# A change to a kernel

A Trainium2 kernel in raw Bass. Each change is traced through the code before it is run; then its result is given, and at the end why.

## The inputs

From the reference program:

~~~python
D_MODEL = 1024
BATCH = 1
SEQ = 256
DEPTH = 1
N_MOD = 6
EPS = 1e-6
GM_CHUNK = 128
GM_HEAD = 128
GM_GROUPS = D_MODEL // GM_HEAD
GM_WIDTH = GM_GROUPS * GM_HEAD
SSM_INNER = 2 * D_MODEL
SSM_HEAD_DIM = 64
SSM_HEADS = SSM_INNER // SSM_HEAD_DIM
SSM_GROUPS = 8
SSM_STATE = 128
SSM_CONV = 4
SSM_CHUNK = 128
CONV_DIM = SSM_INNER + 2 * SSM_GROUPS * SSM_STATE
D_FF = 4 * D_MODEL
IN_SIZES = (GM_WIDTH, GM_WIDTH, SSM_INNER, CONV_DIM, SSM_HEADS, D_MODEL, D_MODEL)
IN_WIDTH = sum(IN_SIZES)
MOBA_HEAD_DIM = 64
MOBA_HEADS = (D_MODEL // 2) // MOBA_HEAD_DIM
MOBA_WIDTH = MOBA_HEADS * MOBA_HEAD_DIM
MOBA_BLOCK = 256
MOBA_TOPK = 3
Q_BLOCK = 128
GLA_HEADS = 4
GLA_VAL_DIM = (D_MODEL // 2) // GLA_HEADS
GLA_KEY_DIM = GLA_VAL_DIM // 2
GLA_VWIDTH = GLA_HEADS * GLA_VAL_DIM
GLA_KWIDTH = GLA_HEADS * GLA_KEY_DIM
GLA_GATE_RANK = 16
GLA_GATE_TAU = 16.0
GLA_CHUNK = 64
MIX_WIDTH = MOBA_WIDTH + GLA_VWIDTH
D_FF_2 = 256 * ((8 * D_MODEL // 3 + 255) // 256)
CONV_WIDTH = 3
def setup_inputs(seed=0):
    out = dict(first_inputs(seed))
    for name, value in second_inputs(seed + 1).items():
        if name != "x":
            out[name + "_2"] = value
    return out
def setup_inputs(seed=0):
    import zlib
    import numpy as np
    out = dict(_drawn_inputs(seed))
    spreads = {}
    factors = {'gm_norm_w': 8.0,
     'gm_bs': 3.605,
     'conv_b': 8.0,
     'd_skip': 5.008,
     'ssm_norm_w': 4.883,
     'attn_norm_g_2': 3.033,
     'b_gate_2': 2.853,
     'gla_norm_g_2': 6.55,
     'ffn_norm_g_2': 3.97,
     'conv_b_2': 4.075,
     'final_norm_g_2': 2.848}
    for name, (base, spread) in spreads.items():
        noise = np.random.default_rng([zlib.crc32(name.encode()), seed]).standard_normal(out[name].shape)
        drawn = base * np.exp(spread * noise) if base else spread * noise
        out[name] = jnp.asarray(drawn.astype(out[name].dtype))
    for name, factor in factors.items():
        out[name] = (out[name] * factor).astype(out[name].dtype)
    return out
~~~

## The kernel

This version passes the check below. Parts that the changes do not touch are left out, as marked.

~~~python
from contextlib import ExitStack, contextmanager
import concourse.bass as bass
from concourse import mybir
ALU = mybir.AluOpType
ACT = mybir.ActivationFunctionType
AX_X = mybir.AxisListType.X
F32 = mybir.dt.float32
F32R = mybir.dt.float32r
U32 = mybir.dt.uint32
P = 128
T = 256
TT = T // P
D = 1024
KT = D // P
EPS = 1e-6
NT = 4
SLOTS = 4
GROUPS_SGU = 8
HEADS = 32
SSD_GROUPS = 8
# ... lines 21 to 36 left out
GROUP, _g = {}, 0
for _name, _c, _n in STAGES:
    GROUP[_name] = _g
    _g += _c * _n
MOD_FIRST = 4
# ... lines 42 to 45 left out
EVAC_XBC, EVAC_ZG, EVAC_FF1, EVAC_IN2, EVAC_UP = 4, 12, 20, 28, 34
# ... lines 47 to 49 left out
def landed_group(g):
    if g < GROUP["zg"]:
        return RAW_FIRST + g
    if g < GROUP["gm"]:
        return RAW_FIRST + GROUP["zg"] + 2 * (g - GROUP["zg"])
    return RAW_FIRST + 8 + g
class Steps:
# ... lines 57 to 63 left out
    def loop(self, trips, per):
        start = self.n
        with self.eng.Fori(0, trips) as i:
            self.base, self.n = i * per + start, 0
            yield i
            assert self.n == per, self.n
        self.base, self.n = 0, start + trips * per
def spread(ap, axis, n):
    ap = ap.unsqueeze(axis)
    shape = list(ap.shape)
    shape[axis] = n
    return ap.broadcast_to(shape)
def two_blocks(nc, panels, x_t, cols_d, square_d, ws_t, bs_rows, wdt_d, wglr_d, wgu_d, rope_d, levels_d, neg_d, out):
    with ExitStack() as ctx:
        def at(name, kb, shape, dt=F32):
            return nc.alloc_sbuf_tensor_at(name, [P] + shape, dt, offset=16896 + int(kb * 1024))
        def sem(name):
            return ctx.enter_context(nc.semaphore(name))
# ... lines 82 to 86 left out
        act_hi = at("act_hi", 56, [KT, T], F32R)
        act_lo = at("act_lo", 64, [KT, T], F32R)
        xbc = at("xbc", 72, [32, T])
        zg = at("zg", 104, [32, T])
# ... lines 91 to 103 stand in the diff
        c_in = at("c_in", 172, [HPG, P])
        state = at("state", 174, [T])
        xw = at("xw", 175, [T])
        b_tok = at("b_tok", 201, [P])
        cbm = at("cbm", 201.5, [2, P])
        tmp_a = at("tmp_a", 160, [KT, T])
        tmp_b = at("tmp_b", 168, [KT, T])
# ... lines 111 to 140 left out
        ones = at("ones", 180.25, [P])
        avg_d = at("avg_d", 180.75, [P])
        avg_g = at("avg_g", 181.25, [P])
# ... lines 144 to 146 left out
        eps = at("eps", 182.625, [1])
        zero8 = at("zero8", 182.6875, [8])
        wst = at("wst", 183, [GROUPS_SGU, P])
        bs_sb = at("bs_sb", 187, [GROUPS_SGU, P])
# ... lines 151 to 160 left out
        dts = at("dts", 194.5, [8, TT, HEADS])
# ... lines 162 to 166 left out
        small = at("small", 204.5, [96])
# ... lines 168 to 170 left out
        upto, after, ident, turn = (square[:, i, :] for i in range(4))
        proj_ps = ctx.enter_context(nc.psum_tensor("proj_ps", [P, 2, NT * T], F32))
        aux = ctx.enter_context(nc.psum_tensor("aux", [P, 4, 512], F32))
# ... lines 174 to 176 left out
        taken = sem("taken")
        used = sem("used")
        evac_act = sem("evac_act")
        evac_dve = sem("evac_dve")
        names = {
            "SP or GpSimd or ACT loads": "cols_in x_in early_in sgu_in late_in",
            "an engine's own steps": "act_step dve_step pool_step",
            "memsets and first conversions": "ready padded c_ready wdt_hi_ok wdt_ok ws_masked exp_a_ok",
            "modulation": "spare_used mod_mm mod_done",
            "RMS norms": "sq_done ms_mm rt_done rs_done nrm_t nrm_hi nrm_lo sqw_done rs_mm ratio_ok res_ok",
            "SGU": "v_ss v_rt v_ready sgu_mm sgu_y sgu_hi sgu_done",
            "dt": "dt_mm dt_abs dt_exp dt_u dt_ln dt_ok wend_mm wend_ok",
# ... lines 189 to 195 stand in the diff
                   "og_mm og_ok og_sq og_ms og_rt gla_f gla_h gla_ok",
            "MoBA": "turn_mm turn_read rope_ok sc_mm max_ok exp_ok p_ok pt_mm pt_ok ym_mm ym_h ym_ok",
            "second MLP": "fpadded fc_pool fc_done fc_silu glu_f glu_h glu_ok",
            "result": "fin_ok stored",
            "a register's wait was carried (read by nobody)": "settled",
        }
        S = {n: sem(n) for line in names.values() for n in line.split()}
        def col(name, k=0, n=1):
            return cols[:, COL[name] + k:COL[name] + k + n]
        def col_at(name, k):
            return cols[:, bass.ds(k + COL[name], 1)]
# ... lines 207 to 229 left out
        def settle(eng):
            eng.sem_inc(S["settled"], 1)
        def flat(ap):
            return ap.rearrange("p a b -> p (a b)")
        @block.gpsimd
        def _(pool):
            step = Steps(pool, S["pool_step"])
# ... lines 237 to 251 left out
            def chunk_taps(c, name, taps):
                for at_col, where, width in ((0, name + "_w", NT * taps), (16, name + "_b", NT)):
                    src = cols[:, bass.ds(c * width + COL[where], width)] if not isinstance(c, int) else col(where, c * width, width)
                    settle(pool)
                    last = nc.gpsimd.tensor_copy(taps_sb[:, at_col:at_col + width], src)
# ... lines 257 to 272 left out
            def ssd_side(g, par):
                pool.wait_ge(S["y_ok"], g + 1)
# ... lines 275 to 277 left out
                nc.gpsimd.tensor_copy(stg[:, par, 3:4], xbc[:, bass.ds(g + 24, 1), :]).then_inc(S["stg_ok"], 1)
                for c in range(2):
# ... lines 280 to 283 left out
                    nc.gpsimd.tensor_tensor(out=a_upto[:, c], in0=spread(dts[:, 1, c, bass.ds(g * HPG, HPG)], 2, P),
                                            in1=spread(upto, 1, HPG), op=ALU.mult).then_inc(S["upto_ok"], 1)
                pool.wait_ge(S["xdt_ok"], g + 1)
                settle(pool)
                nc.gpsimd.tensor_tensor(out=xw[:].rearrange("p (h d) -> p h d", h=HPG),
                                        in0=xdt[:, 0].rearrange("p (h d) -> p h d", h=HPG),
                                        in1=spread(dts[:, 2, 0, bass.ds(g * HPG, HPG)], 2, 64),
                                        op=ALU.mult).then_inc(S["xw_ok"], 1)
                pool.wait_ge(S["ecum_ok"], g + 2)
                nc.gpsimd.tensor_tensor(out=c_in[:], in0=c_in[:], in1=spread(stg[:, par, 3, P:T], 1, HPG),
                                        op=ALU.mult).then_inc(S["cin_ok"], 1)
# ... lines 295 to 305 stand in the diff
                halves = lambda ap: ap.rearrange("p (n m) -> p n m", m=2 * m)
                pool.wait_ge(S["lev_e"], e + 1)
                if e >= 2:
# ... lines 309 to 313 left out
            def fconv_chunk(c, par):
                pool.wait_ge(evac_act, EVAC_UP + c + 1)
# ... lines 316 to 326 left out
        def _(act):
            def split_hi(g, s, rg=None):
                rg = landed_group(g) if rg is None else rg
                act.wait_ge(landed[s], rg * 16 + 16)
                need(act, used, g * SLOTS + (s + 1 - SLOTS))
                nc.scalar.copy(w_hi[:, s, :], raw[:, s, :]).then_inc(hi_done, 1)
            def split_all(g, rg=None):
                for s in range(SLOTS):
                    split_hi(g, s, rg)
            def evac(dst, g, par, func=ACT.Copy):
                act.wait_ge(used, g * SLOTS + SLOTS)
                if not isinstance(g, int):
                    settle(act)
                src = proj_ps[:, par].rearrange("p (n t) -> p n t", n=dst.shape[1])
                if func == ACT.Copy:
                    return nc.scalar.copy(dst, src).then_inc(evac_act, 1)
                return nc.scalar.activation(dst, src, func).then_inc(evac_act, 1)
# ... lines 344 to 355 left out
            def norm_hi(a, shift, beside):
                for k in range(KT):
                    act.wait_ge(S["nrm_t"], KT * a + k + 1)
                    nc.scalar.activation(act_hi[:, k], tmp_a[:, k], ACT.Identity, bias=shift(k)).then_inc(S["nrm_hi"], 1)
# ... lines 360 to 363 left out
            nc.scalar.activation(silu_c[:], col("c", 0, 8), ACT.Silu).then_inc(S["c_ready"], 1)
            nc.scalar.activation(exp_a[:], col("a_log", 0, HEADS), ACT.Exp).then_inc(S["exp_a_ok"], 1)
# ... lines 366 to 371 left out
            nc.scalar.copy(wdt_hi[:], wdt[:]).then_inc(S["wdt_hi_ok"], 1)
            norm_hi(0, lambda k: modc[:, k:k + 1], lambda k: split_hi(0, k // 2) if k % 2 else None)
            for j in range(2):
                split_all(GROUP["v"] + j + 1)
                evac(v_sb[:, :, 512 * j:512 * j + 512], GROUP["v"] + j, j, ACT.Gelu_apprx_tanh)
            act.wait_ge(evac_act, 2)
            for t in range(TT):
                nc.scalar.activation(flat(tmp_b[:, 4 * t:4 * t + 4]), v_sb[:, t], ACT.Square,
# ... lines 380 to 392 stand in the diff
                dst = xbc[:, 4 * c:4 * c + 4] if fixed else xbc[:, bass.ds(c * NT, NT), :]
                settle(act)
                nc.scalar.activation(dst, conv_acc[:, par], ACT.Silu).then_inc(S["xbc_done"], 1)
            def conv_step(c, par, silu=True):
                for s in range(SLOTS):
# ... lines 398 to 403 stand in the diff
            conv_step(1, 1, silu=False)
            with act.Fori(0, 3) as i:
# ... lines 406 to 457 stand in the diff
                act.wait_ge(S["mix_f"], j + 1)
                nc.scalar.copy(act_hi[:, 4 * j:4 * j + 4], zg[:, 16 + 4 * j:20 + 4 * j]).then_inc(S["mix_h"], 1)
            split_all(GROUP["out"] + 1)
# ... lines 461 to 560 left out
            def gate_silu(c, par):
                act.wait_ge(S["fc_done"], c * NT + (NT + NT))
                nc.scalar.activation(fconv_acc[:, par, 0:2], fconv_acc[:, par, 0:2], ACT.Silu).then_inc(S["fc_silu"], 1)
# ... lines 564 to 595 left out
        def _(dve):
            step = Steps(dve, S["dve_step"])
            tt, ts, stt = nc.vector.tensor_tensor, nc.vector.tensor_scalar, nc.vector.scalar_tensor_tensor
            def split_lo(g, s):
                dve.wait_ge(hi_done, g * SLOTS + (s + 1))
                tt(out=w_lo[:, s, :], in0=raw[:, s, :], in1=w_hi[:, s, :].bitcast(F32), op=ALU.subtract).then_inc(taken, 1)
            def split_all(g):
                for s in range(SLOTS):
                    split_lo(g, s)
# ... lines 605 to 615 left out
            def mod_raw_panel(rg, par, s):
                dve.wait_ge(landed[s], rg * 16 + 16)
                mod_panel(raw[:, s], par, s, taken, rg * SLOTS + (s + 1))
            def mod_evac(m):
                dve.wait_ge(S["mod_mm"], m + 1)
                tt(out=modc[:, bass.ds(m * 4, 4)], in0=aux[:, 3, 0:4], in1=cols[:, bass.ds(m * 4 + COL["b_mod"], 4)],
                   op=ALU.add).then_inc(S["mod_done"], 1)
# ... lines 623 to 629 left out
            def norm_apply(a, scale, shift, beside):
                for k in range(KT + 2):
# ... lines 632 to 634 left out
                    if k >= 2:
                        dve.wait_ge(S["nrm_hi"], KT * a + k - 1)
                        stt(out=act_lo[:, k - 2], in0=tmp_a[:, k - 2], scalar=shift(k - 2), in1=act_hi[:, k - 2].bitcast(F32),
                            op0=ALU.add, op1=ALU.subtract).then_inc(S["nrm_lo"], 1)
# ... lines 639 to 646 left out
            def add_residual(j, par, gate=None):
                for nt in range(NT):
                    k = 4 * j + nt
                    src = proj_ps[:, par, nt * T:nt * T + T]
                    if gate is None:
                        last = tt(out=xres[:, k], in0=xres[:, k], in1=src, op=ALU.add)
                    else:
                        last = stt(out=xres[:, k], in0=src, scalar=modc[:, gate + k:gate + k + 1], in1=xres[:, k],
                                   op0=ALU.mult, op1=ALU.add)
                    last.then_inc(S["res_ok"], 1)
            nc.vector.memset(ones[:], 1.0).then_inc(S["ready"], 1)
            nc.vector.memset(avg_d[:], 1.0 / D).then_inc(S["ready"], 1)
            nc.vector.memset(avg_g[:], 1.0 / 256).then_inc(S["ready"], 1)
            nc.vector.memset(avg_v[:], 1.0 / P).then_inc(S["ready"], 1)
# ... lines 661 to 667 stand in the diff
            for s in range(SLOTS):
                mod_raw_panel(0, 0, s)
            for m in range(MOD_SPARE):
                if m == 1:
                    dve.wait_ge(S["mod_mm"], 1)
# ... lines 673 to 678 left out
            dve.wait_ge(S["mod_mm"], 2)
            for s in range(SLOTS):
                mod_raw_panel(1, 1, s)
            dve.wait_ge(S["mod_mm"], MOD_FIRST)
            tt(out=modc[:, 0:16], in0=aux[:, 1, 0:16], in1=col("b_mod", 0, 16), op=ALU.add).then_inc(S["mod_done"], MOD_FIRST)
            dve.wait_ge(S["mod_done"], MOD_FIRST)
            step(ts(out=modc[:, 8:16], in0=modc[:, 8:16], scalar1=1.0, scalar2=None, op0=ALU.add))
            norm_apply(0, lambda k: modc[:, 8 + k:9 + k], lambda k: modc[:, k:k + 1],
# ... lines 687 to 713 stand in the diff
                w = c * (NT * 4) + nt * 4
                step(stt(out=acc, in0=src[:, 1:1 + T], scalar=col_at("conv_w", w + 1), in1=acc, op0=ALU.mult, op1=ALU.add))
                stt(out=acc, in0=src[:, 0:T], scalar=col_at("conv_w", w), in1=acc, op0=ALU.mult,
                    op1=ALU.add).then_inc(S["conv_done"], 1)
            def conv_step(c, par, first=False, last=False):
                for s in range(SLOTS):
                    if not last:
                        split_lo(c + (GROUP["xbc"] + 1), s)
# ... lines 722 to 749 stand in the diff
                   in1=spread(dts[:, 0, :, bass.ds(g * HPG, HPG)], 3, 64), op=ALU.mult).then_inc(S["xdt_ok"], 1)
# ... lines 751 to 806 stand in the diff
                tt(out=ga, in0=ga, in1=gb, op=ALU.add).then_inc(S["mix_f"], 1)
                dve.wait_ge(S["mix_h"], j + 1)
                dve.wait_ge(S["mix_f"], j + 1)
                tt(out=act_lo[:, 4 * j:4 * j + 4], in0=ga, in1=act_hi[:, 4 * j:4 * j + 4].bitcast(F32),
                   op=ALU.subtract).then_inc(S["mix_ok"], 1)
            for j in range(2):
                for s in range(SLOTS - j):
                    split_lo(GROUP["out"] + j + 1, s)
                dve.wait_ge(used, (GROUP["out"] + j + 1) * SLOTS)
# ... lines 816 to 820 left out
            def ff1_step(c, par):
                split_all(c + (GROUP["ff1"] + 1))
                dve.wait_ge(evac_act, c + (EVAC_FF1 + 1))
                tt(out=sq_sb[:, par], in0=relu_sb[:, par], in1=relu_sb[:, par], op=ALU.mult).then_inc(S["sq_ok"], 1)
                dve.wait_ge(S["ffhi_ok"], c + 1)
                tt(out=ff_lo[:, bass.ds(c * NT, NT), :], in0=sq_sb[:, par].rearrange("p (n t) -> p n t", n=NT),
                   in1=ff_hi[:, bass.ds(c * NT, NT), :].bitcast(F32), op=ALU.subtract).then_inc(S["ff_ok"], 1)
# ... lines 828 to 847 left out
            for k in range(KT):
                last = stt(out=xres[:, k], in0=xres[:, k], scalar=col("final_norm_w", k), in1=rs_ps, op0=ALU.mult, op1=ALU.mult)
# ... lines 850 to 1003 left out
        def _(pe):
            mm = nc.tensor.matmul
            def panel(g, s, par, x_hi, x_lo, k0=0, first=False, last=False, rg=None, ks=2, release=1):
                rg = landed_group(g) if rg is None else rg
                pe.wait_ge(taken, rg * SLOTS + (s + 1))
                for nt in range(NT):
                    dst = proj_ps[:, par, nt * T:nt * T + T]
                    for k in range(ks):
                        hi = w_hi[:, s, k * 512 + nt * P:k * 512 + nt * P + P]
                        lo = w_lo[:, s, k * 512 + nt * P:k * 512 + nt * P + P]
                        xh, xl = x_hi[:, k0 + k], x_lo[:, k0 + k]
                        mm(dst, hi, xh, start=first and k == 0 and nt % 2 == 0, stop=False, skip_group_check=True)
                        mm(dst, hi, xl, start=False, stop=False, skip_group_check=True)
                        ins = mm(dst, lo, xh, start=False, stop=last and k == ks - 1, skip_group_check=True)
                ins.then_inc(used, release)
            def chunk(g, par, rg=None, x_ready=None):
                for s in range(SLOTS):
                    if x_ready:
                        pe.wait_ge(x_ready[0], x_ready[1] + 2 * s + 2)
                    panel(g, s, par, act_hi, act_lo, 2 * s, s == 0, s == SLOTS - 1, rg)
            def token_panel(g, s, par):
                pe.wait_ge(taken, landed_group(g) * SLOTS + (s + 1))
                for t in range(TT):
                    dst = proj_ps[:, par, t * 512:t * 512 + 512]
                    for k in range(2):
# ... lines 1029 to 1032 left out
                        ins = mm(dst, xl, wh, start=False, stop=s == SLOTS - 1 and k == 1)
# ... lines 1034 to 1039 left out
            def mean_square(n, j, weighted=False):
                for k in range(4 * j, 4 * j + 4):
                    for w, (sq, done) in enumerate(((tmp_b, "sq_done"), (tmp_a, "sqw_done"))[:1 + weighted]):
                        pe.wait_ge(S[done], (0 if w else KT * n) + k + 1)
                        for t in range(TT):
                            ins = mm(aux[:, 2, w * TT + t:w * TT + t + 1], sq[:, k, t * P:t * P + P], avg_d[:, 0:1],
                                     start=k + w + t == 0, stop=k == KT - 1, skip_group_check=True)
                if j == 1:
                    ins.then_inc(S["ms_mm"], 1)
            def row_of(n):
                pe.wait_ge(S["rs_done"], n + 1)
                mm(aux[:, 3, 0:T], ones[:], flat(diag[:]), start=True, stop=True).then_inc(S["rs_mm"], 1)
            def mod_sum(dst, par):
                for nt in range(NT):
                    ins = mm(dst[:, nt:nt + 1], mod_acc[:, par, nt * P:nt * P + P], ones[:, 0:1], start=True, stop=True)
                ins.then_inc(S["mod_mm"], 1)
            pe.wait_ge(S["ready"], N_READY)
            pe.wait_ge(taken, SLOTS)
# ... lines 1058 to 1062 left out
            pe.wait_ge(S["spare_used"], 2 * SLOTS)
            mod_sum(aux[:, 1, 8:12], 0)
            row_of(0)
            pe.wait_ge(taken, 2 * SLOTS)
# ... lines 1067 to 1075 stand in the diff
                    xh, xl = (a[:, k, t * P:t * P + P] for a in (act_hi, act_lo))
                    dst = aux[:, 0, t * HEADS:t * HEADS + HEADS]
                    mm(dst, xh, wdt_hi[:, k], start=k == 0, stop=False)
# ... lines 1079 to 1092 stand in the diff
            for g in range(GROUPS_SGU):
                for c in range(TT):
                    ins = mm(aux[:, g // 2, (g % 2) * T + c * P:(g % 2) * T + c * P + P], v_sb[:, c, g * P:g * P + P],
# ... lines 1096 to 1106 stand in the diff
                for c in range(2):
                    for pair in range(2):
                        ins = nc.tensor.transpose(aux[:, 0, c * T + pair * P:c * T + pair * P + P], x[:, pair, c * P:c * P + P], ident)
                ins.then_inc(S["t_mm"], 1)
                pe.wait_ge(S["state_ok"], g + 1)
                nc.tensor.transpose(aux[:, 1, T:T + P], b[:, 0:P], ident)
                for c in range(2):
                    ins = mm(aux[:, 1, c * P:c * P + P], b[:, c * P:c * P + P], c_t[:, c * P:c * P + P], start=True, stop=True)
                ins.then_inc(S["cb_mm"], 1)
                for c in range(2):
                    pe.wait_ge(S["upto_ok"], g * 2 + (c + 1))
# ... lines 1118 to 1124 stand in the diff
                mm(aux[:, 0], ones[:], flat(a_upto[:, 1]), start=True, stop=True).then_inc(S["cum_mm"], 1)
                zg_panel(2)
# ... lines 1127 to 1132 stand in the diff
                for h in range(HPG):
                    mm(y(h, 0), xdt[:, 0, 64 * h:64 * h + 64], decay[:, 0, h], start=True, stop=True)
                zg_panel(3)
                pe.wait_ge(S["m_ok"], g * 2 + 2)
                pe.wait_ge(S["state_ok"], g + 2)
                pe.wait_ge(S["cin_ok"], g + 1)
                for h in range(HPG):
# ... lines 1140 to 1165 stand in the diff
                    for s in range(SLOTS):
                        pe.wait_ge(S["yb_ok"], (8 * g + 2 * s) // 4 + 1)
                        panel(GROUP["ssm"] + 2 * j + g, s, j, yb_hi, yb_lo, 8 * g + 2 * s, g == 0 and s == 0, g == 1 and s == 3)
            for j in range(2):
                pe.wait_ge(evac_dve, 3 + j)
# ... lines 1171 to 1178 left out
            with pe.Fori(0, 4) as i:
                for par in range(2):
                    c = i * 2 + par
                    pe.wait_ge(evac_act, c + (EVAC_FF1 - 1))
                    chunk(c + GROUP["ff1"], par, c + landed_group(GROUP["ff1"]), (S["nrm_lo"], KT))
            for j in range(2):
                pe.wait_ge(evac_act, EVAC_FF1 + 7 + j)
# ... lines 1186 to 1200 left out
            for k in range(KT):
# ... lines 1202 to 1204 left out
                ins = mm(dst, wglr_lo[:, k], act_hi[:, k], start=False, stop=k == KT - 1)
# ... lines 1206 to 1368 left out
        "gm_norm_w": tiles(w["gm_norm_w"][0]), "ssm_norm_w": tiles(w["ssm_norm_w"][0]),
        "d_skip": tiles(np.repeat(w["d_skip"][0], 64)), "final_norm_w": tiles(w["final_norm_w"]), "c": tiles(w["c"][0]),
# ... lines 1371 to 1406 left out
~~~

## The check

Each version is built for the chip and then run in the instruction-level simulator with its race detector on. The run must end, and the outputs must be finite and agree with the reference within bounds. A version can fail by a data race, a semaphore race, a deadlock, NaN or inf, wrong values, a read of memory that it has not written, or a refusal by the build. The simulator fills memory that was never written with NaN and refuses most reads of bytes that still belong to an earlier tile.

## Change 1, to the kernel above

~~~diff
--- before.py
+++ after.py
@@ -91,13 +91,16 @@
         u_sb = at("u_sb", 136, [KT, T])
         v_sb = at("v_sb", 144, [TT, D])
         ya_hi = at("ya_hi", 144, [KT, T], F32R)
-        ya_lo = at("ya_lo", 152, [KT, T], F32R)
+        ya_lo = at("ya_lo", 136, [KT, T], F32R)
+        sgu_t = at("sgu_t", 104, [KT, T])
         yb_hi = at("yb_hi", 104, [16, T], F32R)
         yb_lo = at("yb_lo", 88, [16, T], F32R)
-        group_rs = at("group_rs", 136, [8, T])
+        g_diag = at("g_diag", 152, [4, 4, P])
+        g_sq = at("g_sq", 202.5, [2, T])
+        g_stat = at("g_stat", 200.5, [2, SSD_GROUPS, TT])
         conv_acc = at("conv_acc", 152, [2, NT, T])
         conv_in = at("conv_in", 160, [2, NT, T + 3])
-        stg = at("stg", 136, [2, 4, T])
+        stg = at("stg", 152, [2, 4, T])
         a_upto = at("a_upto", 160, [2, HPG, P])
         decay = at("decay", 164, [2, HPG, P])
         xdt = at("xdt", 168, [2, T])
@@ -189,7 +192,7 @@
             "convolution": "conv_pool conv_done xbc_done",
             "SSD": "stg_ok upto_ok xw_ok cin_ok t_mm cb_mm seg_mm cum_mm st_mm y_mm xdt_ok cbm_ok m_ok y_ok "
                    "btok_ok decay_ok ecum_ok state_ok",
-            "gated group norm": "silu_z sig_ok g_ok g2_ok gsum_mm grt_ok yb_f yb_h yb_ok",
+            "gated group norm": "silu_z sig_ok g_ok g2_ok gs_mm gs_ok grt_ok gdiag_ok grow_mm yb_f yb_h yb_ok",
             "mixers' sum": "mix_f mix_h mix_ok",
             "first MLP": "sq_ok ffhi_ok ff_ok",
             "GLA": "wglr_hi_ok wglr_ok glr_mm glr_ok gate_mm gx_abs gx_exp gx_u gx_ln g_log lev_d lev_e lev_x lev_mm lev_ok "
@@ -295,11 +298,11 @@
             pool.wait_ge(S["xbc_done"], 8 + 1)
             pool.wait_ge(S["dt_ok"], 1)
             pool.wait_ge(S["wend_ok"], 1)
-            pool.wait_ge(S["sgu_y"], 2)
-            pool.wait_ge(S["sgu_done"], 1)
-            with pool.Fori(0, 4) as i:
-                ssd_side(i * 2, 0)
+            ssd_side(0, 0)
+            with pool.Fori(0, 3) as i:
                 ssd_side(i * 2 + 1, 1)
+                ssd_side(i * 2 + 2, 0)
+            ssd_side(7, 1)
             q_all = flat(gqk[:, 0:2])
             k_all = flat(gqk[:, 2:4])
             for e, m in enumerate(LEVELS + [P]):
@@ -380,13 +383,19 @@
                                      accum_out=small[:, t:t + 1]).then_inc(S["v_ss"], 1)
             act.wait_ge(S["v_ss"], 2)
             nc.scalar.activation(small[:, 2:4], small[:, 0:2], ACT.Sqrt, bias=eps[:], scale=1.0 / D).then_inc(S["v_rt"], 1)
-            for j in range(2):
-                split_all(GROUP["u"] + j + 1)
-                evac(u_sb[:, 4 * j:4 * j + 4], GROUP["u"] + j, j, ACT.Gelu_apprx_tanh)
-            act.wait_ge(S["dt_abs"], 1)
-            nc.scalar.activation(dts[:, 5], dts[:, 4], ACT.Exp, scale=-1.0).then_inc(S["dt_exp"], 1)
-            act.wait_ge(S["dt_u"], 1)
-            nc.scalar.activation(dts[:, 7], dts[:, 6], ACT.Ln).then_inc(S["dt_ln"], 1)
+            for s in range(SLOTS):
+                split_hi(GROUP["u"] + 1, s)
+                if s == 0:
+                    act.wait_ge(S["dt_abs"], 1)
+                    nc.scalar.activation(dts[:, 5], dts[:, 4], ACT.Exp, scale=-1.0).then_inc(S["dt_exp"], 1)
+                if s == 1:
+                    act.wait_ge(S["dt_u"], 1)
+                    nc.scalar.activation(dts[:, 7], dts[:, 6], ACT.Ln).then_inc(S["dt_ln"], 1)
+            evac(u_sb[:, 0:4], GROUP["u"], 0, ACT.Gelu_apprx_tanh)
+            act.wait_ge(S["wend_mm"], 1)
+            nc.scalar.activation(dts[:, 2, 0], aux[:, 1, 0:HEADS], ACT.Exp).then_inc(S["wend_ok"], 1)
+            split_all(GROUP["u"] + 2)
+            evac(u_sb[:, 4:8], GROUP["u"] + 1, 1, ACT.Gelu_apprx_tanh)
             act.wait_ge(S["padded"], 1)
             def conv_silu(c, par, fixed):
                 act.wait_ge(S["conv_done"], c * NT + (NT + NT))
@@ -398,6 +407,9 @@
                     split_hi(c + (GROUP["xbc"] + 1), s, c + (landed_group(GROUP["xbc"]) + 1))
                     if silu and s == 1:
                         conv_silu(c - 2, par, False)
+                if isinstance(c, int) and c == 0:
+                    act.wait_ge(S["sgu_y"], 2)
+                    nc.scalar.copy(ya_hi[:], u_sb[:]).then_inc(S["sgu_hi"], 1)
                 need(act, S["conv_done"], c * NT)
                 evac(conv_in[:, par, :, 3:3 + T], c + GROUP["xbc"], par)
             conv_step(0, 0, silu=False)
@@ -406,52 +418,69 @@
                 conv_step(i * 2 + 2, 0)
                 conv_step(i * 2 + 3, 1)
             conv_silu(6, 0, True)
-            conv_silu(7, 1, True)
-            act.wait_ge(S["wend_mm"], 1)
-            nc.scalar.activation(dts[:, 2, 0], aux[:, 0, 0:HEADS], ACT.Exp).then_inc(S["wend_ok"], 1)
-            act.wait_ge(S["sgu_y"], 2)
-            nc.scalar.copy(ya_hi[:], u_sb[:]).then_inc(S["sgu_hi"], 1)
             act.wait_ge(S["sgu_done"], 1)
             act.wait_ge(S["wdt_ok"], 1)
-            act.wait_ge(S["dt_mm"], 1)
             for dst, src in ((rope_sb, rope_d), (level_sb, levels_d), (neg_sb, neg_d), (wgu, wgu_d), (wglr, wglr_d)):
                 act.dma_start(dst[:], src).then_inc(S["late_in"], 16)
-            def ssd_act(g, par):
+            zg0 = landed_group(GROUP["zg"])
+            split_all(GROUP["zg"] + 1)
+            evac(zg[:, 0:4], GROUP["zg"], 0)
+            conv_silu(7, 1, True)
+            def gate_silu(g):
+                z = zg[:, bass.ds(g * 2, 2), :]
+                settle(act)
+                nc.scalar.activation(z, z, ACT.Silu).then_inc(S["silu_z"], 1)
+            def gated_square(g):
+                act.wait_ge(S["g_ok"], g + 1)
+                act.wait_ge(S["gs_mm"], g + 1)
+                settle(act)
+                nc.scalar.activation(g_sq[:], xbc[:, bass.ds(g * 2, 2), :], ACT.Square).then_inc(S["g2_ok"], 1)
+            def group_mean(g):
+                act.wait_ge(S["gs_mm"], g + 2)
+                settle(act)
+                nc.scalar.copy(g_stat[:, 0, bass.ds(g, 1)].rearrange("p a t -> p (a t)"), aux[:, 1, 3 * P:3 * P + TT]
+                                      ).then_inc(S["gs_ok"], 1)
+            def ssd_act(g, par, first=False, last=False):
                 act.wait_ge(S["cb_mm"], g + 1)
                 nc.scalar.copy(b_tok[:], aux[:, 1, T:T + P]).then_inc(S["btok_ok"], 1)
                 for c in range(2):
                     act.wait_ge(S["seg_mm"], g * 2 + (c + 3))
                     nc.scalar.activation(flat(decay[:, c]), aux[:, 2 + c], ACT.Exp).then_inc(S["decay_ok"], 1)
-                nxt, landed_nxt = g + (GROUP["zg"] + 1), g * 2 + (landed_group(GROUP["zg"]) + 2)
+                nxt = g + (GROUP["zg"] + 2)
+                landed_nxt = landed_group(nxt) if last else g * 2 + (zg0 + 4)
                 split_hi(nxt, 0, landed_nxt)
                 act.wait_ge(S["cum_mm"], g + 2)
                 nc.scalar.activation(flat(c_in[:]), aux[:, 0], ACT.Exp).then_inc(S["ecum_ok"], 1)
+                if not first:
+                    gated_square(g - 1)
                 split_hi(nxt, 1, landed_nxt)
                 act.wait_ge(S["st_mm"], g + 1)
+                if not first:
+                    group_mean(g - 1)
                 nc.scalar.copy(state[:], aux[:, 1, 0:T]).then_inc(S["state_ok"], 1)
                 split_hi(nxt, 2, landed_nxt)
                 split_hi(nxt, 3, landed_nxt)
-                evac(zg[:, bass.ds(g * NT, NT), :], g + GROUP["zg"], par)
-            with act.Fori(0, 4) as i:
-                ssd_act(i * 2, 0)
+                if not last:
+                    evac(zg[:, bass.ds(g * NT + NT, NT), :], g + (GROUP["zg"] + 1), 1 - par)
+                gate_silu(g)
+            ssd_act(0, 0, first=True)
+            with act.Fori(0, 3) as i:
                 ssd_act(i * 2 + 1, 1)
-            act.wait_ge(evac_act, EVAC_ZG + 8)
-            for q in range(4):
-                nc.scalar.activation(zg[:, 4 * q:4 * q + 4], zg[:, 4 * q:4 * q + 4], ACT.Silu).then_inc(S["silu_z"], 1)
-            nc.scalar.activation(zg[:, 16:32], zg[:, 16:32], ACT.Sigmoid).then_inc(S["sig_ok"], 1)
-            split_hi(GROUP["gm"] + 1, 0)
-            for q in range(4):
-                act.wait_ge(S["g_ok"], q + 1)
-                nc.scalar.activation(zg[:, 4 * q:4 * q + 4], xbc[:, 4 * q:4 * q + 4], ACT.Square).then_inc(S["g2_ok"], 1)
-            for s in range(1, SLOTS):
-                split_hi(GROUP["gm"] + 1, s)
-            for q in range(4):
-                act.wait_ge(S["gsum_mm"], q + 1)
-                nc.scalar.activation(flat(group_rs[:, 2 * q:2 * q + 2]), aux[:, q], ACT.Sqrt, bias=eps[:]).then_inc(S["grt_ok"], 1)
+                ssd_act(i * 2 + 2, 0)
+            ssd_act(7, 1, last=True)
+            gated_square(7)
+            group_mean(7)
+            nc.scalar.activation(zg[:, 16:24], zg[:, 16:24], ACT.Sigmoid).then_inc(S["sig_ok"], 1)
+            split_hi(GROUP["ssm"], 0)
+            act.wait_ge(S["gs_ok"], SSD_GROUPS + 1)
+            nc.scalar.activation(g_stat[:, 1], g_stat[:, 0], ACT.Sqrt, bias=eps[:]).then_inc(S["grt_ok"], 1)
+            split_hi(GROUP["ssm"], 1)
+            nc.scalar.activation(zg[:, 24:32], zg[:, 24:32], ACT.Sigmoid).then_inc(S["sig_ok"], 1)
             for q in range(4):
                 act.wait_ge(S["yb_f"], q + 1)
                 nc.scalar.copy(yb_hi[:, 4 * q:4 * q + 4], xbc[:, 4 * q:4 * q + 4]).then_inc(S["yb_h"], 1)
-            split_all(GROUP["ssm"])
+                if q < 2:
+                    split_hi(GROUP["ssm"], q + 2)
             for j in range(2):
                 split_all(GROUP["ssm"] + 2 * j + 1)
                 split_all(GROUP["ssm"] + 2 * j + 2)
@@ -661,7 +690,7 @@
             nc.vector.memset(eps[:], EPS).then_inc(S["ready"], 1)
             nc.vector.memset(zero8[:], 0.0).then_inc(S["ready"], 1)
             for n, (name, credit) in enumerate((("conv_done", NT), ("xbc_done", 1), ("seg_mm", 2), ("cum_mm", 1), ("ecum_ok", 1),
-                                                ("state_ok", 1), ("y_ok", 2), ("fc_done", NT), ("glu_f", 1))):
+                                                ("state_ok", 1), ("y_ok", 2), ("gs_mm", 1), ("gs_ok", 1), ("fc_done", NT), ("glu_f", 1))):
                 nc.vector.memset(junk[:, n:n + 1], 0.0).then_inc(S[name], credit)
             dve.wait_ge(S["cols_in"], 16)
             dve.wait_ge(S["c_ready"], 1)
@@ -687,27 +716,43 @@
                        lambda k: split_lo(0, k // 2) if k % 2 else None)
             dve.wait_ge(S["wdt_hi_ok"], 1)
             tt(out=wdt_lo[:], in0=wdt[:], in1=wdt_hi[:].bitcast(F32), op=ALU.subtract).then_inc(S["wdt_ok"], 1)
-            for g in range(1, GROUP["xbc"] + 1):
+            for g in range(1, GROUP["u"] + 1):
                 split_all(g)
-                if g == 3:
-                    dve.wait_ge(S["v_rt"], 1)
-                    step(nc.vector.reciprocal(small[:, 4:6], small[:, 2:4]))
-                    for t in range(TT):
-                        ts(out=v_sb[:, t], in0=v_sb[:, t], scalar1=small[:, 4 + t:5 + t], scalar2=None,
-                           op0=ALU.mult).then_inc(S["v_ready"], 1)
+            u1 = GROUP["u"] + 1
             dve.wait_ge(S["dt_mm"], 1)
             step(tt(out=dts[:, 3], in0=aux[:, 0, 0:TT * HEADS].rearrange("p (t h) -> p t h", t=TT),
                     in1=spread(col("dt_bias", 0, HEADS), 1, TT), op=ALU.add))
             stt(out=dts[:, 4], in0=dts[:, 3], scalar=-1.0, in1=dts[:, 3], op0=ALU.mult, op1=ALU.max).then_inc(S["dt_abs"], 1)
+            split_lo(u1, 0)
             dve.wait_ge(S["dt_exp"], 1)
             ts(out=dts[:, 6], in0=dts[:, 5], scalar1=1.0, scalar2=None, op0=ALU.add).then_inc(S["dt_u"], 1)
+            split_lo(u1, 1)
             dve.wait_ge(S["dt_ln"], 1)
             softplus_rest(dts[:, 5], dts[:, 6], dts[:, 7], dts[:, 4])
             step(stt(out=dts[:, 0], in0=dts[:, 3], scalar=0.0, in1=dts[:, 7], op0=ALU.max, op1=ALU.add))
             dve.wait_ge(S["exp_a_ok"], 1)
             stt(out=dts[:, 1], in0=dts[:, 0], scalar=-1.0, in1=spread(exp_a[:], 1, TT), op0=ALU.mult,
                 op1=ALU.mult).then_inc(S["dt_ok"], 1)
+            split_lo(u1, 2)
+            dve.wait_ge(S["v_rt"], 1)
+            step(nc.vector.reciprocal(small[:, 4:6], small[:, 2:4]))
+            for t in range(TT):
+                ts(out=v_sb[:, t], in0=v_sb[:, t], scalar1=small[:, 4 + t:5 + t], scalar2=None,
+                   op0=ALU.mult).then_inc(S["v_ready"], 1)
+            split_lo(u1, 3)
             nc.vector.memset(conv_in[:, :, :, 0:3], 0.0).then_inc(S["padded"], 1)
+            split_all(GROUP["xbc"])
+            dve.wait_ge(S["sgu_in"], 32)
+            dve.wait_ge(evac_act, EVAC_XBC)
+            for g in range(GROUPS_SGU):
+                if g % 2 == 0:
+                    dve.wait_ge(S["sgu_mm"], g // 2 + 1)
+                last = stt(out=sgu_t[:, g].rearrange("p (c i) -> p c i", c=TT),
+                           in0=aux[:, g // 2, (g % 2) * T:(g % 2) * T + T].rearrange("p (c i) -> p c i", c=TT),
+                           scalar=col("gm_norm_w", g), in1=spread(bs_sb[:, g], 1, TT), op0=ALU.mult, op1=ALU.add)
+            last.then_inc(S["sgu_y"], 1)
+            dve.wait_ge(S["sgu_y"], 1)
+            tt(out=u_sb[:], in0=u_sb[:], in1=sgu_t[:], op=ALU.mult).then_inc(S["sgu_y"], 1)
             def last_taps(c, par, nt):
                 dve.wait_ge(S["conv_pool"], c * NT + (nt + 1))
                 acc, src = conv_acc[:, par, nt], conv_in[:, par, nt]
@@ -722,28 +767,22 @@
                     if not first:
                         last_taps(c - 1, 1 - par, s)
             conv_step(0, 0, first=True)
+            dve.wait_ge(S["sgu_hi"], 1)
+            dve.wait_ge(S["sgu_y"], 2)
+            tt(out=ya_lo[:], in0=u_sb[:], in1=ya_hi[:].bitcast(F32), op=ALU.subtract).then_inc(S["sgu_done"], 1)
             conv_step(1, 1)
             with step.loop(3, 2 * NT) as i:
                 conv_step(i * 2 + 2, 0)
                 conv_step(i * 2 + 3, 1)
-            conv_step(8, 0, last=True)
-            dve.wait_ge(S["sgu_in"], 32)
-            dve.wait_ge(evac_act, EVAC_XBC)
-            dve.wait_ge(S["xbc_done"], 9)
-            for g in range(GROUPS_SGU):
-                if g % 2 == 0:
-                    dve.wait_ge(S["sgu_mm"], g // 2 + 1)
-                last = stt(out=tmp_b[:, g].rearrange("p (c i) -> p c i", c=TT),
-                           in0=aux[:, g // 2, (g % 2) * T:(g % 2) * T + T].rearrange("p (c i) -> p c i", c=TT),
-                           scalar=col("gm_norm_w", g), in1=spread(bs_sb[:, g], 1, TT), op0=ALU.mult, op1=ALU.add)
-            last.then_inc(S["sgu_y"], 1)
-            dve.wait_ge(S["sgu_y"], 1)
-            tt(out=u_sb[:], in0=u_sb[:], in1=tmp_b[:], op=ALU.mult).then_inc(S["sgu_y"], 1)
-            dve.wait_ge(S["sgu_hi"], 1)
-            dve.wait_ge(S["sgu_y"], 2)
-            tt(out=ya_lo[:], in0=u_sb[:], in1=ya_hi[:].bitcast(F32), op=ALU.subtract).then_inc(S["sgu_done"], 1)
-            def ssd_dve(g, par):
-                rg = g * 2 + (landed_group(GROUP["zg"]) + 1)
+            zg0 = landed_group(GROUP["zg"])
+            dve.wait_ge(S["mod_mm"], MOD_FIRST - 1)
+            for s in range(SLOTS):
+                mod_raw_panel(zg0 + 1, 0, s)
+            for s in range(SLOTS):
+                split_lo(GROUP["zg"] + 1, s)
+                last_taps(7, 1, s)
+            mod_evac(MOD_FIRST)
+            def ssd_dve(g, par, first=False, last=False):
                 dve.wait_ge(S["t_mm"], g + 1)
                 tt(out=xdt[:].rearrange("p c (h d) -> p c h d", h=HPG),
                    in0=aux[:, 0].rearrange("p (c h d) -> p c h d", c=2, h=HPG),
@@ -751,56 +790,65 @@
                 dve.wait_ge(S["btok_ok"], g + 1)
                 tt(out=cbm[:], in0=aux[:, 1, 0:2 * P].rearrange("p (c i) -> p c i", c=2), in1=spread(upto, 1, 2),
                    op=ALU.mult).then_inc(S["cbm_ok"], 1)
-                dve.wait_ge(S["mod_mm"], g + (MOD_FIRST - 1))
+                dve.wait_ge(S["mod_mm"], g + MOD_FIRST)
                 for c in range(2):
-                    mod_raw_panel(rg, par, 2 * c)
-                    mod_raw_panel(rg, par, 2 * c + 1)
+                    if not last:
+                        mod_raw_panel(g * 2 + (zg0 + 3), 1 - par, 2 * c)
+                        mod_raw_panel(g * 2 + (zg0 + 3), 1 - par, 2 * c + 1)
                     dve.wait_ge(S["decay_ok"], g * 2 + (c + 1))
                     dve.wait_ge(S["cbm_ok"], g + 1)
                     tt(out=decay[:, c], in0=decay[:, c], in1=spread(cbm[:, c], 1, HPG), op=ALU.mult).then_inc(S["m_ok"], 1)
                 for s in range(SLOTS):
-                    split_lo(g + (GROUP["zg"] + 1), s)
+                    split_lo(g + (GROUP["zg"] + 2), s)
                 dve.wait_ge(S["y_mm"], g + 1)
                 for pair in range(2):
-                    last = stt(out=xbc[:, bass.ds(g * 2 + pair, 1), :].rearrange("p a t -> p (a t)"), in0=stg[:, par, pair],
-                               scalar=col_at("d_skip", g * 2 + pair), in1=aux[:, 2, pair * T:pair * T + T],
-                               op0=ALU.mult, op1=ALU.add)
-                last.then_inc(S["y_ok"], 1)
-                mod_evac(g + MOD_FIRST)
-            with step.loop(4, 2 * SLOTS) as i:
-                ssd_dve(i * 2, 0)
+                    last_y = stt(out=xbc[:, bass.ds(g * 2 + pair, 1), :].rearrange("p a t -> p (a t)"), in0=stg[:, par, pair],
+                                 scalar=col_at("d_skip", g * 2 + pair), in1=aux[:, 2, pair * T:pair * T + T],
+                                 op0=ALU.mult, op1=ALU.add)
+                last_y.then_inc(S["y_ok"], 1)
+                if not last:
+                    mod_evac(g + (MOD_FIRST + 1))
+                dve.wait_ge(S["silu_z"], g + 1)
+                dve.wait_ge(S["y_ok"], g + 3)
+                y = xbc[:, bass.ds(g * 2, 2), :]
+                tt(out=y, in0=y, in1=zg[:, bass.ds(g * 2, 2), :], op=ALU.mult).then_inc(S["g_ok"], 1)
+            ssd_dve(0, 0, first=True)
+            with step.loop(3, 2 * SLOTS) as i:
                 ssd_dve(i * 2 + 1, 1)
+                ssd_dve(i * 2 + 2, 0)
+            ssd_dve(7, 1, last=True)
             dve.wait_ge(S["mod_done"], 12)
             step(ts(out=modc[:, 32:40], in0=modc[:, 32:40], scalar1=1.0, scalar2=None, op0=ALU.add))
-            dve.wait_ge(S["y_ok"], 2 + SSD_GROUPS)
+            def branch_gm(j):
+                dve.wait_ge(S["sig_ok"], 1)
+                dve.wait_ge(used, (GROUP["gm"] + j + 1) * SLOTS)
+                tt(out=zg[:, 16 + 4 * j:20 + 4 * j], in0=zg[:, 16 + 4 * j:20 + 4 * j],
+                   in1=proj_ps[:, j].rearrange("p (n t) -> p n t", n=NT), op=ALU.mult).then_inc(evac_dve, 1)
+            branch_gm(0)
+            dve.wait_ge(S["grt_ok"], 1)
+            step(nc.vector.reciprocal(g_stat[:, 1], g_stat[:, 1]))
             for q in range(4):
-                dve.wait_ge(S["silu_z"], q + 1)
-                tt(out=xbc[:, 4 * q:4 * q + 4], in0=xbc[:, 4 * q:4 * q + 4], in1=zg[:, 4 * q:4 * q + 4],
-                   op=ALU.mult).then_inc(S["g_ok"], 1)
-            split_all(GROUP["gm"] + 1)
+                tt(out=g_diag[:, q], in0=spread(ident, 1, 4), in1=spread(g_stat[:, 1, 2 * q:2 * q + 2].rearrange("p g t -> p (g t)"), 2, P),
+                   op=ALU.mult).then_inc(S["gdiag_ok"], 1)
+            split_lo(GROUP["ssm"], 0)
             for q in range(4):
-                dve.wait_ge(S["grt_ok"], q + 1)
-                step(nc.vector.reciprocal(group_rs[:, 2 * q:2 * q + 2], group_rs[:, 2 * q:2 * q + 2]))
+                dve.wait_ge(S["grow_mm"], q + 1)
                 for k in range(4 * q, 4 * q + 4):
-                    last = stt(out=xbc[:, k], in0=xbc[:, k], scalar=col("ssm_norm_w", k), in1=group_rs[:, k // 2],
-                               op0=ALU.mult, op1=ALU.mult)
+                    last = stt(out=xbc[:, k], in0=xbc[:, k], scalar=col("ssm_norm_w", k),
+                               in1=aux[:, q, (k // 2 % 2) * T:(k // 2 % 2) * T + T], op0=ALU.mult, op1=ALU.mult)
                 last.then_inc(S["yb_f"], 1)
+                if q < 3:
+                    split_lo(GROUP["ssm"], q + 1)
                 dve.wait_ge(S["yb_h"], q + 1)
+                dve.wait_ge(S["yb_f"], q + 1)
                 tt(out=yb_lo[:, 4 * q:4 * q + 4], in0=xbc[:, 4 * q:4 * q + 4], in1=yb_hi[:, 4 * q:4 * q + 4].bitcast(F32),
                    op=ALU.subtract).then_inc(S["yb_ok"], 1)
-                if q == 1:
-                    dve.wait_ge(S["sig_ok"], 1)
-                    dve.wait_ge(used, (GROUP["gm"] + 1) * SLOTS)
-                    tt(out=zg[:, 16:20], in0=zg[:, 16:20], in1=proj_ps[:, 0].rearrange("p (n t) -> p n t", n=NT),
-                       op=ALU.mult).then_inc(evac_dve, 1)
-            split_all(GROUP["ssm"])
-            dve.wait_ge(used, (GROUP["gm"] + 2) * SLOTS)
-            tt(out=zg[:, 20:24], in0=zg[:, 20:24], in1=proj_ps[:, 1].rearrange("p (n t) -> p n t", n=NT),
-               op=ALU.mult).then_inc(evac_dve, 1)
+            branch_gm(1)
             for j in range(2):
                 split_all(GROUP["ssm"] + 2 * j + 1)
                 split_all(GROUP["ssm"] + 2 * j + 2)
                 ga, gb = zg[:, 16 + 4 * j:20 + 4 * j], zg[:, 24 + 4 * j:28 + 4 * j]
+                dve.wait_ge(S["sig_ok"], 2)
                 dve.wait_ge(used, (GROUP["ssm"] + 2 * j + 2) * SLOTS)
                 tt(out=gb, in0=gb, in1=proj_ps[:, j].rearrange("p (n t) -> p n t", n=NT), op=ALU.mult).then_inc(evac_dve, 1)
                 dve.wait_ge(evac_dve, 3 + j)
@@ -1067,9 +1115,6 @@
             mod_sum(aux[:, 1, 12:16], 1)
             for j in range(2):
                 chunk_tokens(GROUP["v"] + j, j, (S["nrm_lo"], 0))
-            for j in range(2):
-                pe.wait_ge(evac_act, j + 1)
-                chunk(GROUP["u"] + j, j)
             pe.wait_ge(S["wdt_ok"], 1)
             for t in range(TT):
                 for k in range(KT):
@@ -1079,14 +1124,13 @@
                     mm(dst, xh, wdt_lo[:, k], start=False, stop=False)
                     ins = mm(dst, xl, wdt_hi[:, k], start=False, stop=k == KT - 1)
             ins.then_inc(S["dt_mm"], 1)
-            with pe.Fori(0, 4) as i:
-                for par in range(2):
-                    c = i * 2 + par
-                    pe.wait_ge(evac_act, c + (EVAC_XBC - 1))
-                    chunk(c + GROUP["xbc"], par, c + landed_group(GROUP["xbc"]))
+            pe.wait_ge(evac_act, 1)
+            chunk(GROUP["u"], 0)
             pe.wait_ge(S["dt_ok"], 1)
             pe.wait_ge(S["early_in"], 32)
-            mm(aux[:, 0, 0:HEADS], after, dts[:, 1, 0], start=True, stop=True).then_inc(S["wend_mm"], 1)
+            mm(aux[:, 1, 0:HEADS], after, dts[:, 1, 0], start=True, stop=True).then_inc(S["wend_mm"], 1)
+            pe.wait_ge(evac_act, 2)
+            chunk(GROUP["u"] + 1, 1)
             pe.wait_ge(S["v_ready"], 2)
             pe.wait_ge(S["ws_masked"], 1)
             pe.wait_ge(S["wend_ok"], 1)
@@ -1096,11 +1140,33 @@
                              wst[:, g], start=True, stop=True)
                 if g % 2:
                     ins.then_inc(S["sgu_mm"], 1)
-            def ssd(g, par):
-                zg_panel = lambda s: panel(g + GROUP["zg"], s, par, act_hi, act_lo, 2 * s, s == 0, s == SLOTS - 1,
-                                           g * 2 + landed_group(GROUP["zg"]))
+            with pe.Fori(0, 4) as i:
+                for par in range(2):
+                    c = i * 2 + par
+                    pe.wait_ge(evac_act, c + (EVAC_XBC - 1))
+                    chunk(c + GROUP["xbc"], par, c + landed_group(GROUP["xbc"]))
+            zg0 = landed_group(GROUP["zg"])
+            pe.wait_ge(evac_act, EVAC_ZG - 1)
+            chunk(GROUP["zg"], 0)
+            pe.wait_ge(S["sgu_y"], 1)
+            pe.wait_ge(taken, (zg0 + 2) * SLOTS)
+            mod_sum(aux[:, 3, 0:4], 0)
+            def group_sum(g):
+                pe.wait_ge(S["g2_ok"], g + 1)
+                pe.wait_ge(S["gs_ok"], g + 1)
+                for k in range(2):
+                    for t in range(TT):
+                        ins = mm(aux[:, 1, 3 * P + t:3 * P + t + 1], g_sq[:, k, t * P:t * P + P], avg_g[:, 0:1],
+                                 start=k + t == 0, stop=k == 1, skip_group_check=True)
+                ins.then_inc(S["gs_mm"], 1)
+            def ssd(g, par, first=False, last=False):
+                x_hi, x_lo = (ya_hi, ya_lo) if last else (act_hi, act_lo)
+                zg_panel = lambda s: panel(g + (GROUP["zg"] + 1), s, 1 - par, x_hi, x_lo, 2 * s, s == 0, s == SLOTS - 1,
+                                           g * 2 + (zg0 + 2))
                 x, b, c_t = stg[:, par, 0:2], stg[:, par, 2], stg[:, par, 3]
-                pe.wait_ge(evac_act, g + (EVAC_ZG - 1))
+                pe.wait_ge(evac_act, g + EVAC_ZG)
+                if last:
+                    pe.wait_ge(S["sgu_done"], 1)
                 zg_panel(0)
                 pe.wait_ge(S["stg_ok"], g + 1)
                 pe.wait_ge(S["ecum_ok"], g + 1)
@@ -1118,7 +1184,7 @@
                     if c == 0:
                         pe.wait_ge(S["y_ok"], g + 2)
                     else:
-                        pe.wait_ge(S["mod_done"], g + MOD_FIRST)
+                        pe.wait_ge(S["mod_done"], g + (MOD_FIRST + 1))
                     mm(aux[:, 2 + c], after, flat(a_upto[:, c]), start=True, stop=True).then_inc(S["seg_mm"], 1)
                 zg_panel(1)
                 pe.wait_ge(S["xdt_ok"], g + 1)
@@ -1127,6 +1193,8 @@
                 pe.wait_ge(S["xw_ok"], g + 1)
                 pe.wait_ge(S["btok_ok"], g + 1)
                 pe.wait_ge(S["cbm_ok"], g + 1)
+                if not first:
+                    group_sum(g - 1)
                 mm(aux[:, 1, 0:T], b_tok[:], xw[:], start=True, stop=True).then_inc(S["st_mm"], 1)
                 y = lambda h, c: aux[64 * (h % 2):64 * (h % 2) + 64, 2, (h // 2) * T + c * P:(h // 2) * T + c * P + P]
                 pe.wait_ge(S["m_ok"], g * 2 + 1)
@@ -1140,26 +1208,23 @@
                     mm(y(h, 1), xdt[:, 1, 64 * h:64 * h + 64], decay[:, 1, h], start=True, stop=False)
                     ins = mm(y(h, 1), state[:, 64 * h:64 * h + 64], c_in[:, h], start=False, stop=True)
                 ins.then_inc(S["y_mm"], 1)
-                pe.wait_ge(taken, g * (2 * SLOTS) + (landed_group(GROUP["zg"]) + 2) * SLOTS)
-                mod_sum(aux[:, 3, 0:4], par)
-            pe.wait_ge(S["sgu_y"], 1)
-            with pe.Fori(0, 4) as i:
-                ssd(i * 2, 0)
+                if not last:
+                    pe.wait_ge(taken, g * (2 * SLOTS) + (zg0 + 4) * SLOTS)
+                    mod_sum(aux[:, 3, 0:4], 1 - par)
+            ssd(0, 0, first=True)
+            with pe.Fori(0, 3) as i:
                 ssd(i * 2 + 1, 1)
-            pe.wait_ge(S["sgu_done"], 1)
-            for j in range(2):
-                pe.wait_ge(evac_act, EVAC_ZG + 7 + j)
-                for s in range(SLOTS):
-                    panel(GROUP["gm"] + j, s, j, ya_hi, ya_lo, 2 * s, s == 0, s == SLOTS - 1)
-                if j == 0:
-                    pe.wait_ge(S["mod_done"], 12)
-                    for grp in range(8):
-                        pe.wait_ge(S["g2_ok"], grp // 2 + 1)
-                        for k in range(2):
-                            ins = mm(aux[:, grp // 2, (grp % 2) * T:(grp % 2) * T + T], avg_g[:], zg[:, 2 * grp + k],
-                                     start=k == 0, stop=k == 1)
-                        if grp % 2:
-                            ins.then_inc(S["gsum_mm"], 1)
+                ssd(i * 2 + 2, 0)
+            ssd(7, 1, last=True)
+            pe.wait_ge(evac_act, EVAC_ZG + 8)
+            for s in range(SLOTS):
+                panel(GROUP["gm"] + 1, s, 1, ya_hi, ya_lo, 2 * s, s == 0, s == SLOTS - 1)
+                if s == 0:
+                    group_sum(7)
+                for q in ((), (), (0, 1), (2, 3))[s]:
+                    pe.wait_ge(S["gdiag_ok"], q + 1)
+                    pe.wait_ge(*((S["ecum_ok"], 9), (S["gs_ok"], 9), (S["y_ok"], 10), (S["mod_done"], 12))[q])
+                    mm(aux[:, q], ones[:], flat(g_diag[:, q]), start=True, stop=True).then_inc(S["grow_mm"], 1)
             for j in range(2):
                 pe.wait_ge(evac_dve, j + 1)
                 for g in range(2):
~~~

### Trace

1. Hunks in order.
- SBUF: `ya_lo` moves to 136 (on `u_sb`), `sgu_t` at 104 (on `zg`), `g_diag` and `stg` at 152, `g_sq` at 202.5, `g_stat` at 200.5.
- Semaphores: `gs_mm gs_ok gdiag_ok grow_mm` replace `gsum_mm`.
- Pool: drops the `sgu_y`, `sgu_done` waits; SSD loop peeled to 0, (1..6), 7.
- ACT: dt and `wend` work moved among the u splits; `ya_hi` copy into `conv_step(0)`; `dt_mm` wait dropped; one zg group run ahead; per-group silu, square, mean; two sigmoids.
- DVE: credits `gs_mm`, `gs_ok` 1 each; dt, v scaling, SGU moved early; `ya_lo` in place; mod panels shifted one group; gate multiply per group; `g_diag`.
- PE: dt before u; `wend` to `aux` bank 1; SGU before xbc; `group_sum` in bank 1, columns 384:386; `grow_mm` into banks 0 to 3.

2. SBUF ranges, in KiB. `g_sq` is 2×256×4 B = 2, so 202.5 to 204.5, between `cbm` (201.5 to 202.5) and `small`. `g_stat` is 128 B at 200.5, ending before `b_tok` at 201; `dts` is 194.5 to 196.5. Other tensors in these ranges stand in lines left out. `stg` is 152 to 160, on `conv_acc`; Pool waits `xbc_done >= 9`, the credit plus eight silus, which are the last readers of `conv_acc`. `g_diag` (152 to 160) is written by DVE after `step` and `grt_ok`; the last `stg` readers are DVE's y write, Pool's `cin_ok` step and PE's ssd(7), all upstream of `y_mm` 8, `g_ok` 8, `gs_ok` 9, `grt_ok`. Ordered.

3. `v_sb` (144 to 152) against `ya_hi` and `conv_acc`. `ya_hi` is written after `sgu_y >= 2`, which follows `sgu_mm` 4, the last read of `v_sb`. `v_sb` is 2×1024×4 B = 8 KiB, so it does not reach 152. `conv_in` (160 to about 168.1) overlaps `tmp_a`/`tmp_b`; the memset follows `v_rt`, hence `v_ss` 2 and the Square into `tmp_b`, and `nrm_lo` reads come earlier on DVE with `step` waits between.

4. `sgu_t` on `zg[:, 0:8]`. DVE reads it in the `sgu_y` 2 multiply; ACT writes `zg[:, 0:4]` after its `sgu_done` wait. `ya_lo` in place reads `u_sb` after `sgu_hi`, so the ACT copy has finished reading. Closed by `act.wait_ge(S["sgu_done"], 1)`.

5. Early counts. `evac_act`: v gives 1, 2, u gives 3, 4 = `EVAC_XBC`, xbc 5 to 12, zg0 13, ssd_act(g) 14+g up to 20 = `EVAC_FF1`. Cycle test: ACT `split_hi(u+1, 0)` needs `used` of u slot 0, which PE gives after `dt_mm`; `dt_abs` needs only `dt_mm`. ACT `wend_mm` wait needs `dt_ok`, which needs `dt_ln`, issued earlier. PE `v_ready` 2 comes before `split_lo(u1, 3)`, and `chunk(u+1)` slot 3 needs that split, which follows. DVE `split_all(xbc)` needs ACT `split_all(u+2)`, needing `used` of u+1: available. DVE then waits `evac_act` 4 and `sgu_mm`, both reachable. ACT `conv_step(0)` splits before the `sgu_y` wait need PE xbc0, after SGU matmuls. No cycle.

6. Early PSUM. `dt_mm` writes bank 0; DVE reads it before `dt_abs`; SGU overwrites after `v_ready`. `wend` writes bank 1, whose last reader was the `modc[:, 0:16]` add, upstream of `nrm_lo`. ACT's Exp of bank 1 precedes SGU through `wend_ok`. `mod_sum(aux[:, 3, 0:4], 0)` waits `sgu_y >= 1`, attached to the last SGU read.

7. Mod counts. `mod_mm` is 4, then 5 at the lone `mod_sum`, then 6+g; `mod_evac(4)` waits 5, `mod_evac(g+5)` waits g+6. `mod_done` ends 4+1+7 = 12. PE seg c=1 waits g+5, given by `mod_evac(g+4)`. Landed groups: zg0+1 mod, zg0+2 zg1, g·2+zg0+3 mod, split g·2+zg0+4. For g=7 the PE panel uses zg0+16; `landed_group(gm)` = RAW_FIRST+8+GROUP["zg"]+8 = zg0+16 if zg holds 8 groups, as 32/NT says. ACT g=6 splits zg0+16, g=7 `landed_group(gm+1)` = zg0+17. Consistent. `mod_acc` slot 1−par in g is reused after `mod_mm >= g+4`, the sum two back.

8. Bank 1 inside ssd(g), g ≥ 1. `group_sum(g-1)` writes after `btok_ok` and `cbm_ok` g+1, so earlier readers are done. Its first matmul clears the bank's bits; t=1, k=0 overwrites column 385, k=1 accumulates; `st_mm` then starts fresh. ACT reads columns 384:386 only after `st_mm >= g+1`, so no PE write overlaps; the next PE write waits `state_ok >= g+2`, on the copy after `group_mean` in ACT's FIFO. `group_sum(7)` follows ssd(7)'s `state_ok` 9 wait and `gs_ok` 8. `group_mean(7)` is followed by `grow_mm` q=1 waiting `gs_ok` 9.

9. Gate chain. `gate_silu(g)` reads `zg[:, 2g:2g+2]`, written by evac of zg group g//2 on ACT. For g=0 that evac gave `evac_act` 13; no ACT wait on `evac_act` is printed between, and the removed `act.wait_ge(evac_act, EVAC_ZG + 8)` was the old guard. Is there an indirect order? ssd(0) on PE waits only `evac_act >= 12`. ssd_act(0) waits `cb_mm` 1, needing `stg_ok`, from Pool after `xbc_done` 9, which is `conv_silu(7)` issued after that evac on ACT; completion of a later instruction in the strict FIFO covers it. For g=1 PE waits 13; for g ≥ 2, group g//2 has count 13+g//2 ≤ g+12, waited by PE ssd(g), seen by ACT through `cb_mm`. Covered.

10. Sigmoids. `zg[:, 16:24]` is groups 4, 5 (17, 18), `zg[:, 24:32]` groups 6, 7 (19, 20). PE ssd(7) waits 19. Group 7's evac (20) is in ssd_act(6). The second sigmoid follows `gs_ok >= 9`, from `gs_mm` 9, after PE's `evac_act >= 20`. Covered. The first needs only 18.

11. `gated_square(g)` waits `g_ok` g+1 and `gs_mm` g+1 (credit plus sums 0..g−1), freeing `g_sq`. Cycle test: ACT in g waits `g_ok` g, DVE's end of g−1 needs `silu_z` g and `y_mm` g, both earlier. PE `group_sum(g-1)` needs `g2_ok` g, issued after `cum_mm` g+2, earlier on PE. `y_ok` g+3 is the write just made. Pool stages z-free `xbc` tiles 2g, 2g+1 before DVE overwrites them via `y_mm`.

12. Tail. ACT `split_hi(ssm, 0)` needs gm+1 slot 0 used; PE does it after `evac_act` 20. `split_hi(ssm,1)` needs slot 1, before any `gdiag` wait. PE s=2 waits `gdiag_ok` after `branch_gm(0)` (gm finished in ssd(7)) and `grt_ok`. ACT `split_hi(ssm, 2)` after `yb_f` 1 needs slot 2, done. DVE q=1's `split_lo(ssm,2)` follows `yb_h` 1; q=2's needs slot 3 used, done before `grow_mm` 3. No cycle. Bank 3's last reader `decay` Exp precedes `gdiag` through `gs_ok`. Bank 0: `ecum_ok` 9.

13. `yb_hi` is `zg[:, 0:16]`, read last by `g_ok` 8, upstream. `yb_lo` (88 to 104) is `xbc[:, 16:32]`, dead after staging. Values: `g_stat[p, g, t]` holds the token mean over 256 channels; `ones` times `g_diag` rows it as (g, t, token), and `(k//2%2)*T` selects the group. Matches. `late_in` loads lose `dt_mm` but `sgu_done` implies it; their destinations are left out.

14. No fault was found. The riskiest accesses are the bank 1 sharing, closed by `act.wait_ge(S["st_mm"], g + 1)` and `state_ok`, and `gate_silu(0)`, ordered indirectly, for example through `xbc_done`. Extra loop registers and unprinted allocations remain a risk. The version is expected to pass.

Verdict before the run: it passes the check (chance of passing: 62 in 100).

### Result

The version passed the check.

## Why change 1 passed

A near version failed with a data race:

~~~text
PsumBankConflict: PSUM bank conflict (core 0): Activation READ(aux) and the earlier PE WRITE(aux) both use PSUM bank 5, partitions 0-31, and nothing orders them: the earlier instruction is PE instruction #1464 and engine Activation is only synchronized with PE instructions through #1463.
Prior Instruction I-5020 :  PE Matmult out=[dt.float32@aux_set+512:[[2048, 128], [1, 256]]] in=[dt.float32@xw_76_set:[[256, 128], [1, 256]], dt.float32@b_tok_77_set:[[128, 128], [1, 128]]] start_tensor_calc=True stop_tensor_calc=True tile_size=(128, 128) tile_position=(0, 0)  update:S[st_mm]++1
[cut]
~~~

From that version to this one:

~~~diff
--- before.py
+++ after.py
@@ -455,7 +455,7 @@
                     gated_square(g - 1)
                 split_hi(nxt, 1, landed_nxt)
+                act.wait_ge(S["st_mm"], g + 1)
                 if not first:
                     group_mean(g - 1)
-                act.wait_ge(S["st_mm"], g + 1)
                 nc.scalar.copy(state[:], aux[:, 1, 0:T]).then_inc(S["state_ok"], 1)
                 split_hi(nxt, 2, landed_nxt)
~~~

The weakest place is bank 1 of `aux` inside `ssd(g)` for g ≥ 1. PE issues `group_sum(g - 1)` into columns 384:386 and, with no wait between, `mm(aux[:, 1, 0:T], b_tok[:], xw[:], ...)`, which increments `st_mm`. On its own, `group_mean(g - 1)` waits only for `gs_mm >= g + 1`, which the last matmul of `group_sum` gives. In the near version ACT could therefore read columns 384:386 while the `st_mm` matmul wrote columns 0:256 of the same bank.

The message names that matmul (inputs `xw` and `b_tok`, update `S[st_mm]++1`) as PE #1464, with ACT synchronized only through #1463, likely the `gs_mm` matmul. The message is cut before it names the ACT read. It is the copy in `group_mean`, the only read that the moved wait newly covers, since the `state` copy followed the `st_mm` wait in both versions.

The rule is in the message and in the Trainium skill, page "PSUM — Partial Sum Buffer": two engines on one bank and quadrant collide even at disjoint columns, so the guard goes by bank. That page reports an error status and wrong reads on trn2; a chip run of either version is not run.

Here `act.wait_ge(S["st_mm"], g + 1)` stands before `group_mean(g - 1)`. PE's next write to bank 1 waits for `state_ok >= g + 2`, incremented by the `state` copy that ACT issues after `group_mean`.

The trace in hindsight. Step 8 decided it: it placed the read of columns 384:386 after `st_mm >= g+1`, the wait the near version had too late. Step 14 named the same line.

One false phrase, step 2: the last `stg` readers are not "all upstream of `y_mm` 8". DVE's y write waits for `y_mm >= g + 1`, so for g = 7 it follows `y_mm` 8; it is upstream of `g_ok` 8, and the order to `g_diag` still holds. The staging of `xbc` tiles 2g, 2g+1 that step 11 relies on is in left-out lines.

Steps 2 and 13 rested on unprinted allocations, steps 3 and 5 on the unprinted `need` and `step`, step 7 on an inferred eight zg groups. The pass settles, for the build and simulator, the doubts on loop registers, SBUF overlaps and the indirect order of `gate_silu(0)`.

To carry over. When a change puts a small new result into spare columns of a PSUM bank that PE goes on writing, check that its reader waits for the last PE write issued to that bank before PE's next guarded point, not only for the matmul that produced its own columns.
